# A change to a kernel

A Trainium2 kernel in raw Bass. Each change is traced through the code before it is run; then its result is given, and at the end why.

## The inputs

From the reference program:

~~~python
D_MODEL = 2048
BATCH = 1
SEQ = 512
DEPTH = 1
MEM_LEN = 256
MIX_W = D_MODEL
LRU_W = MIX_W // 4
LRU_BLOCKS = 4
LRU_CONV = 4
LRU_C = 8.0
ML_W = 3 * MIX_W // 8
ML_HEADS = 4
ML_DH = ML_W // ML_HEADS
ML_QKV_BLOCK = 4
ML_CONV = 4
ML_CHUNK = 128
MO_W = MIX_W - LRU_W - ML_W
MO_HEADS = 6
MO_DH = MO_W // MO_HEADS
MOBA_BLOCK = 256
MOBA_TOPK = 3
MOBA_Q_CHUNK = 16
XA_HEADS = 4
XA_DH = 128
XA_W = XA_HEADS * XA_DH
RMS_EPS = 1e-6
LN_EPS = 1e-5
NEG_INF = -1e30
SPLIT_SIZES = (LRU_W, LRU_W, ML_W, ML_W, ML_W, ML_HEADS, ML_HEADS, MO_W, MO_W, MO_W, MO_W)
IN_COLS = sum(SPLIT_SIZES)
SPLIT_POINTS = tuple(int(v) for v in np.cumsum(SPLIT_SIZES)[:-1])
N_MEM = 256
EPS = 1e-6
NEG = -1e30
POOL_WINDOWS = (2, 4, 8, 16)
POOL_GROUPS = 4
POOL_GW = D_MODEL // 8
POOL_W = POOL_GROUPS * POOL_GW
SWA_CONFIGS = ((128, 1), (512, 4), (2048, 16))
SWA_GROUPS = 3
SWA_HPG = 4
SWA_HEADS = SWA_GROUPS * SWA_HPG
HEAD_DIM = 128
SWA_QKV = SWA_HEADS * HEAD_DIM
BLK = 128
GLA_HEADS = 4
def setup_inputs(seed=0):
    out = dict(first_inputs(seed))
    for name, value in second_inputs(seed + 1).items():
        if name != "x":
            out[name + "_2"] = value
    return out
def setup_inputs(seed=0):
    import zlib
    import numpy as np
    out = dict(_drawn_inputs(seed))
    spreads = {}
    factors = {'lru_ba': 8.0,
     'lru_bx': 8.0,
     'ml_conv_b': 3.846,
     'ml_bi': 8.0,
     'ml_norm_g': 5.972,
     'xa_norm_g': 8.0,
     'mem_norm_g': 8.0,
     'g_mem_2': 8.0,
     'pool_scale_2': 21.849,
     'w_alpha_2': 4.757,
     'b_alpha_2': 8.0,
     'g_gla_2': 8.0,
     'w_br_swa_2': 3.183}
    for name, (base, spread) in spreads.items():
        noise = np.random.default_rng([zlib.crc32(name.encode()), seed]).standard_normal(out[name].shape)
        drawn = base * np.exp(spread * noise) if base else spread * noise
        out[name] = jnp.asarray(drawn.astype(out[name].dtype))
    for name, factor in factors.items():
        out[name] = (out[name] * factor).astype(out[name].dtype)
    return out
~~~

## The kernel

This version passes the check below. Parts that the changes do not touch are left out, as marked.

~~~python
from contextlib import ExitStack
import concourse.bass as bass
from concourse import mybir
ALU = mybir.AluOpType
ACT = mybir.ActivationFunctionType
AX = mybir.AxisListType.X
F32 = mybir.dt.float32
F32R = mybir.dt.float32r
U32 = mybir.dt.uint32
P = 128
T = 512
NT = T // P
D = 2048
KT = D // P
# ... lines 15 to 36 left out
M_REGION = 44480
PHASES = [("kv", 32, 2), ("lru", 16, 8), ("ml", 36, 18), ("moba", 48, 24), ("wout", 32, 16),
          ("xq", 8, 4), ("xwo", 8, 16), ("gv", 16, 2), ("gla", 32, 16), ("merge_g", 48, 32), ("swa", 80, 40),
          ("mem", 16, 8), ("merge_sm", 80, 64), ("pool", 32, 16), ("merge_p", 48, 32), ("wout2", 32, 16)]
H4, Q2 = {}, {}
# ... lines 42 to 48 left out
STACKS = [[("mix_norm_g", 16), ("xa_norm_g", 16), ("mem_norm_g", 16), ("final_norm_g", 16),
# ... lines 50 to 70 left out
class Events:
    def __init__(self, sem, names):
        self.sem, self.names = sem, names.split()
# ... lines 74 to 78 left out
        self.eng, self.sem, self.base, self.n = eng, sem, 0, 0
# ... lines 80 to 87 left out
        self.before = self.base + self.n
# ... lines 89 to 92 left out
def build(nc, a, out, stop=None):
    with ExitStack() as ctx:
# ... lines 95 to 100 left out
        def at(name, shape, offset, dt=F32):
            return nc.alloc_sbuf_tensor_at(name, shape, dt, offset=offset)
# ... lines 103 to 125 left out
        m_at = take(M_REGION)
        m_end = m_at + M_REGION
        raw = keep("raw", [P, RING, HALF])
        xy_at = take(KT * T * 4)
        xy = at("xy", [P, KT, T], xy_at)
# ... lines 131 to 136 left out
        ones = keep("ones", [P, P])
# ... lines 138 to 142 left out
        def col(name, k=0):
            return par[:, PARAM[name] + k:PARAM[name] + k + 1]
# ... lines 145 to 150 left out
        S = [psum(f"s{i}") for i in range(4)]
        TB = [psum("t0"), psum("t1")]
        def sem(name):
            return ctx.enter_context(nc.semaphore(name))
# ... lines 155 to 158 left out
        bank_free = [sem("bank_free0"), sem("bank_free1")]
# ... lines 160 to 170 left out
        x3_spill = nc.dram_tensor("x3_spill", (T, D), F32, kind="Internal").ap()
        def wait(eng, ev, name, task=0):
            eng.wait_ge(ev.sem, ev.value(name, task))
        pro = Region((m_at, m_end))
        mem_tok = pro("mem_tok", [P, 4, D])
        x_t = at("x_t", [P, KT, T], m_at)
        stack = [pro(f"stack{i}", [P, P]) for i in range(3)]
        lru_wa, lru_wx = pro("lru_wa", [P, 4, P]), pro("lru_wx", [P, 4, P])
        x_tok = at("x_tok", [P, NT, D], xy_at)
# ... lines 180 to 182 left out
        unread = at("unread", [P, D], kv1_at)
        r_diag = at("r_diag", [P, 8, P], kv2_at)
        x_n = [at(f"x_n{i}", [P, T], kv2_at + 4096 + 2048 * i) for i in range(2)]
        lru = Region((m_at, m_at + 32768))
        l_xp = lru("l_xp", [P, 3 + T])
        l_w = lru("l_w", [P, 2, P])
        l_xc, l_tr, l_ti, l_t, l_rd, l_q, l_a, l_s, l_h, l_tz, l_sz = [
            lru(f"l_{n}", [P, T]) for n in "xc tr ti t rd q a s h tz sz".split()]
        ml = Region((m_at, m_at + 27648), (m_at + 32768, m_end))
        mb = Region((m_at + 27648, m_at + 32768))
# ... lines 193 to 203 left out
        r_ig, r_f, r_b, r_r = [mr(f"r_{n}", [P, T]) for n in "ig f b r".split()]
# ... lines 205 to 207 left out
        mo = Region((m_at, m_end))
        a_v, a_q, a_k, a_vt, a_z = [mo(f"a_{n}", [P, T]) for n in "v q k vt z".split()]
# ... lines 210 to 212 left out
        nrm = Region((m_at, m_end))
        n_acc, n_sq, n_x0, n_x1, n_rstd, n_t0, n_t1 = [
            nrm(f"n_{n}", [P, T]) for n in "acc sq x0 x1 rstd t0 t1".split()]
        b_q = nrm("b_q", [P, T])
        b_st = [nrm(f"b_st{i}", [P, 12]) for i in range(2)]
        b_l = [nrm("b_l0", [P, 1024]), at("b_l1", [P, 1024], m_at + 8192)]
        b_pt = nrm("b_pt", [P, 1024])
# ... lines 220 to 230 stand in the diff
        g_kkt, g_at, g_mask = [gl(f"g_{n}", [P, NT, P]) for n in "kkt at mask".split()]
        g_keep = gl("g_keep", [P, T // 2])
        g_wh, g_wr = gl("g_wh", [96, P]), gl("g_wr", [96, P], F32R)
        g_st, g_dp = gl("g_st", [P, 3, GLA_DV]), gl("g_dp", [P, 4])
# ... lines 235 to 237 left out
        g_kt, g_kk, g_x, g_b, g_e, g_y, g_qt = [gl(f"g_{n}", [P, T]) for n in "kt kk x b e y qt".split()]
# ... lines 239 to 241 left out
        mg = Region((m_at + 32768, m_end))
        e_th, e_tmp = [mg("e_th0", [P, T]), mg("e_th1", [P, T])], mg("e_tmp", [P, T])
        yh = at("yh", [P, 8, T], m_at, F32R)
        yl = at("yl", [P, 8, T], m_at + 16384, F32R)
        y_f = at("y_f", [P, 8, T], m_at + 16384)
        sw = Region((m_at + 8192, m_at + 16384), (m_at + 24576, m_end), (kv1_at, kv1_at + 8192))
# ... lines 248 to 250 left out
        w_v, w_q, w_k, w_z = [sw(f"w_{n}", [P, T]) for n in "v q k z".split()]
# ... lines 252 to 257 left out
        po = Region((m_at + 32768, m_end), (kv1_at, kv1_at + 8192), (kv2_at, kv2_at + 8192))
# ... lines 259 to 270 left out
        mm = Region((m_at + 32768, m_end), (kv1_at, kv1_at + 8192))
        c_q, c_z0, c_z1 = [mm(f"c_{n}", [P, T]) for n in "q z0 z1".split()]
# ... lines 273 to 276 left out
        x3t = at("x3t", [P, NT, D], m_at)
        g_row = at("g_row", [P, D], m_at + 32768)
        y_tok = at("y_tok", [P, NT, D], xy_at)
# ... lines 280 to 291 left out
        def need(eng, s, n):
            if ready(n):
                eng.wait_ge(s, n)
        att_s, att_l, att_e, att_p, att_c = [sem(f"att_{n}") for n in
                                             "scores logits exps probs_t probs_copied".split()]
        att_o, att_ok, att_y, att_vt, att_vc = [sem(f"att_{n}") for n in
                                                        "out out_kept y v_t v_copied".split()]
        att_k, att_rc, att_w = [sem(f"att_{n}") for n in "k sums_inverted weighted".split()]
        norm_sum, norm_root, norm_t, norm_hi = [sem(f"norm_{n}") for n in "sum root t hi".split()]
# ... lines 301 to 304 left out
        in_ss, in_root, in_rec, in_diag, r_rows, r_mem_kept = [sem(f"in_{n}") for n in "ss root rec diag rows mem_kept".split()]
# ... lines 306 to 309 left out
        mlg_in, mlg_hi, mlg_ready, mlg_done = [sem(f"mlg_{n}") for n in "in hi ready done".split()]
# ... lines 311 to 317 left out
        gla_wh, gla_zp, gla_ln, gla_bc, gla_ex = [sem(f"gla_{n}") for n in "wh zp ln bc ex".split()]
        gla_w_hi, gla_w_split, mlg_split = sem("gla_w_hi"), sem("gla_w_split"), sem("mlg_split")
        gla_act = events("gla_act", "z0 z1 sq root hi0 hi1")
        gla_kkt_done, gla_qt = sem("gla_kkt_done"), sem("gla_qt")
        gla_dve = events("gla_dve", "kt kk at st o")
# ... lines 323 to 330 stand in the diff
        swa_act = events("swa_act", "e2 w z n0 n1 n2 n3 c0 c1 c2 c3")
        mem_act = events("mem_act", "z")
        moz_act = events("moz_act", "z")
# ... lines 334 to 337 left out
        pool_wh, pool_ph, pool_lo = [sem(f"pool_{n}") for n in "wh ph lo".split()]
        ml_gate, ml_conv, ml_var = events("ml_gate", "rows"), sem("ml_conv"), sem("ml_var")
        yh_f, yh_hi = [sem(n) for n in "yh_f yh_hi".split()]
        merged_done, lru_c, lru_lam = sem("merged_done"), sem("lru_c"), sem("lru_lam")
        n_x = [n_x0, n_x1]
        gate_rows, gate_sel = xy[:, 9, :], small[:, 40:48]
# ... lines 344 to 360 left out
        OUT_PARTS = [(t, c, c + n) for t, n in enumerate((1024, 1024, 1024, T)) for c in range(0, D, n)]
# ... lines 362 to 369 left out
        def decays(dec, r):
            return dec.rearrange("p (a r o) -> p r a o", r=2, o=1)[:, r].to_broadcast([P, 4, 64])
        named = {"mix_norm_g": a["mix_norm_g"][0], "xa_norm_g": a["xa_norm_g"][0],
                 "mem_norm_g": a["mem_norm_g"][0], "final_norm_g": a["final_norm_g"],
# ... lines 374 to 390 left out
        def _(sp):
            def half(b, j, src, n=P, ks=8, off=0, s=None):
                slot = j % RING
                if s is None:
                    need(sp, lo_done, th(b, j) - RING)
                dst = raw[:, slot, :].rearrange("p (k n) -> p k n", n=P)[:, off:off + ks, 0:n]
                sp.dma_start(dst, src.rearrange("(k p) n -> p k n", p=P)).then_inc(
# ... lines 398 to 409 left out
            def kv_rows(j):
                need(sp, lo_done, j + 1 - RING)
# ... lines 412 to 470 left out
            loop("xwo", 2, 4, xwo_loads)
# ... lines 472 to 481 left out
            def merge_loads(name, w_branch, branch):
                b0 = H4[name]
                def gate(b, j, n):
                    unit(b, j, w2, n * P + C_GATE + branch * D)
# ... lines 486 to 505 left out
            def merge_sm_loads(b, i):
                for t in range(4):
                    unit(b, 5 * t, w2, i * 4 * P + C_GATE + 1 * D + t * P)
                    unit(b, 5 * t + 2, w2, i * 4 * P + C_GATE + 3 * D + t * P)
# ... lines 510 to 530 left out
        def _(pool):
# ... lines 532 to 540 left out
            make(pool.memset(ones[:], 1.0))
# ... lines 542 to 558 left out
        def _(pe):
            def bank_wait(b, q):
                need(pe, bank_free[q % 2], b + q // 2)
            def accumulate(b, j, dst, kts, kk, hi, lo, cols, first, last, fresh=None, done=True, step=1, part=False):
                slot = j % RING
                pe.wait_ge(lo_done, th(b, j))
                for n, kt in enumerate(kts):
# ... lines 566 to 570 left out
                    for m, (w, x) in enumerate(((wh, hi), (wh, lo), (wl, hi))):
                        ins = pe.matmul(dst, w, x[:, kt, c0:c1], start=first and n == 0 and m == 0,
# ... lines 573 to 575 left out
            def unit(b, j, qb, q, cols=(0, T), fresh=None, among=None, behind={}):
                bank_wait(qb, q)
                dst = proj[q % 2][:, 0:cols[1] - cols[0]]
# ... lines 579 to 581 left out
                for k0, k1 in zip([0] + ends, ends):
                    accumulate(b, j + k0 // 8, dst, range(k0, k1), k0 % 8, ht_hi, ht_lo, cols, k0 == 0, k1 == 16, f,
# ... lines 584 to 588 left out
            def transposes(dst, srcs):
                for n, src in enumerate(srcs):
                    k, m = src.shape
                    ins = pe.transpose(dst[0:m, n * P:n * P + k], src, ident[0:k, 0:k])
                return ins
# ... lines 594 to 596 left out
            def params(dst, stacks):
                at_col = 0
                for s in stacks:
                    n = sum(x[1] for x in STACKS[s])
                    ins = pe.transpose(dst[:, at_col:at_col + n], stack[s][0:n, :], ident[0:n, 0:n])
                    at_col += n
                ins.then_inc(par_pe, 1)
            def mem_cols(x, k):
# ... lines 605 to 607 left out
                elif x:
# ... lines 609 to 687 left out
            def narrow(dst, w, n, fresh=None):
                for kt in range(KT):
                    if fresh is not None:
                        pe.wait_ge(ht_ready, fresh + kt + 1)
                    for m, x in enumerate((ht_hi, ht_lo)):
                        ins = pe.matmul(dst, w[:, kt * n:kt * n + P], x[:, kt, :], start=kt == 0 and m == 0,
# ... lines 694 to 698 left out
            for pr in range(ML_PAIRS):
# ... lines 700 to 725 left out
                def ml_o(x):
# ... lines 727 to 729 left out
                    elif x == 1:
# ... lines 731 to 734 left out
                def ml_rows(hh):
# ... lines 736 to 738 left out
                    elif pr:
# ... lines 740 to 742 left out
                    signal(pe.matmul(S[3][:], r_sel[0:36, h:h + 1].to_broadcast([36, P]), r_sp[0:36, :],
                                     start=True, stop=True), f"la{hh}")
                def ml_mask(hh):
                    wait(pe, ml_act, f"f{hh}", pr)
                    signal(pe.matmul(S[3][:].rearrange("p (c n) -> p c n", n=P), i_r[:],
                                     m_neg[:].rearrange("p (c n) -> p c n", c=1).to_broadcast([P, NT, P]),
                                     start=False, stop=True, skip_group_check=True), f"lb{hh}")
                def ml_scores(hh):
                    wait(pe, ml_dve, "k2", pr)
                    wait(pe, ml_act, "q2", pr)
                    for name, bank, parts in (("a", (S[0], S[2]), ((0, 0),)), ("b", (S[1], S[3]), ((1, 0), (3, 384))),
# ... lines 754 to 756 left out
                        elif hh and name == "b":
                            wait(pe, ml_act, "d1", pr)
                        elif hh:
                            wait(pe, ml_dve, "ot0", pr)
                        for kt, c0 in parts:
                            kk, qq = slice(kt * P, kt * P + P), slice(kt * P, T)
                            dst = bank[hh][:, c0:c0 + T - kt * P]
                            pe.matmul(dst, m_k[:, 2 * hh, kk], m_q[:, 3 * hh, qq], start=True, stop=False)
                            ins = pe.matmul(dst, m_k[:, 1, kk], m_q[:, 1 + hh, qq], start=False, stop=True)
# ... lines 766 to 810 left out
            def scores(n, q, k, geo, k0=None, all_taken=None):
                pe.wait_ge(att_ok, n + 1)
                for t, (b0, nb) in enumerate(geo):
                    if k0 is not None and t < NT - 1:
                        pe.wait_ge(att_k, k0 + t + 1)
                    elif k0 is not None:
# ... lines 817 to 881 left out
            def token_sums(count, acc, dst):
                pe.wait_ge(norm_acc, count)
                for t in range(NT):
                    ins = pe.matmul(dst[:, 4 * t:4 * t + 4], acc[:, t * P:(t + 1) * P], ones[:, 0:4], start=True, stop=True)
                ins.then_inc(norm_sum, 1)
            b, qb, wb = H4["xq"], Q2["xq"], H4["xwo"]
            def xa_scores(h):
                taken(qb, h)
                for x in range(2):
                    if h == 0:
                        pe.wait_ge(att_ok, A_XA + 1)
                    elif h == 2:
                        pe.wait_ge(yh_ready, YH_XA + 1)
                    elif h == 3:
# ... lines 896 to 923 left out
            def xwo_part(kt):
                for q in range(2):
                    if kt == 0:
                        bank_wait(Q2["xwo"], q)
# ... lines 928 to 948 left out
            xa_probs(3, range(2))
            xa_turn(3)
            xa_products(3, (2, 3))
# ... lines 952 to 970 stand in the diff
                    pe.wait_ge(ht_ready, HT_U + kt + 1)
                    wh, wl = [w[:, kt % RING, blk * T:blk * T + T] for w in (w_hi, w_lo)]
                    for m, (x, w) in enumerate(((ht_hi, wh), (ht_lo, wh), (ht_hi, wl))):
# ... lines 974 to 978 left out
            v_rows(0, 0, [0])
            v_rows(0, 1, [0])
            bank_wait(Q2["gv"], 0)
# ... lines 982 to 994 stand in the diff
            ins.then_inc(r_pe, 1)
            v_rows(1, 1, range(4))
            v_rows(1, 2, [0])
# ... lines 998 to 1220 left out
            def y2_rows(fb, t, kp):
# ... lines 1222 to 1231 left out
                elif kp == 7:
                    ins.then_inc(y2_pe, 1)
            for fb in range(4):
# ... lines 1235 to 1237 left out
                elif fb > 1:
# ... lines 1239 to 1249 left out
        def _(act):
            link = Chain(act, act_chain)
            last_half = NH
            def ahead(b, j, halves=2, extra=None):
                for d in range(halves):
# ... lines 1255 to 1261 left out
                    need(act, half_done, th(b, jj) - RING)
# ... lines 1263 to 1266 left out
            def phase_end():
                phase[0] += 1
                act.wait_ge(act_chain, link.base + link.n)
                act.sem_inc(act_phase, 1)
# ... lines 1271 to 1278 left out
            def mem_high(k):
                act.wait_ge(mem_t[0], k + 1)
                act.activation(ht_hi[:, k, 0:M], S[k % 2][:, 0:M], ACT.Copy, scale=col("mem_norm_g", k)).then_inc(mem_hi, 1)
            squared = [0]
            def in_square(n):
# ... lines 1284 to 1292 left out
                act.activation(unread[:], src, ACT.Square, accum_out=r_in[:, n:n + 1]).then_inc(in_ss, 1)
# ... lines 1294 to 1299 left out
            for kt in range(KT):
# ... lines 1301 to 1308 left out
                if kt == 11:
                    act.wait_ge(in_ss, 8)
                    act.activation(r_in, r_in, ACT.Sqrt, scale=1.0 / D, bias=eps_rms).then_inc(in_root, 1)
# ... lines 1312 to 1338 left out
            def squares(src, dst, n, gain=1.0, added=None):
                need(act, norm_acc, n if added is None else added)
                act.activation(dst, src, ACT.Square, scale=gain).then_inc(norm_sq, 1)
# ... lines 1342 to 1344 left out
            act.activation(lru_half_c, lru_half_c, ACT.Ln, bias=ones[:, 0:1]).then_inc(lru_lam, 1)
# ... lines 1346 to 1389 left out
            for pr in range(ML_PAIRS):
# ... lines 1391 to 1418 left out
                def ml_vt(x):
# ... lines 1420 to 1423 left out
                    elif x == 1:
# ... lines 1425 to 1429 left out
                def ml_oz(x):
# ... lines 1431 to 1436 left out
                    act.sem_inc(free, 1)
                def ml_z(x):
                    src, free = ml_in(6 + x)
                    signal(act.activation(xy[:, 4 + 3 * pr + x, :], src[:], ACT.Tanh, scale=0.5), f"z{x}")
# ... lines 1441 to 1459 left out
                if pr == 0:
# ... lines 1461 to 1465 left out
                    act.activation(r_b[0:4, :], r_b[0:4, :], ACT.Ln, bias=ones[0:4, 0:1]).then_inc(mlg_act.sem, 1)
# ... lines 1467 to 1506 left out
            def exps(n, st, l, geo, masked):
                offs = [sum(g[1] for g in geo[:t]) * P for t in range(NT)]
                for t, (b0, nb) in enumerate(geo):
                    act.wait_ge(att_l, n * 4 + t + 1)
                    lt = l[:, offs[t]:offs[t] + nb * P]
                    act.activation(lt, lt if masked else S[t][:, 0:nb * P], ACT.Exp, bias=st[:, t:t + 1],
                                   accum_out=st[:, 4 + t:5 + t]).then_inc(att_e, 1)
# ... lines 1514 to 1524 left out
            def y_highs(ks):
                for k in ks:
                    act.activation(ht_hi[:, k, :], xy[:, k, :], ACT.Copy).then_inc(norm_hi, 1)
# ... lines 1528 to 1565 left out
            def wout_iter(b, qb, i, x_back, begun=False, us=range(2)):
                for u in us:
# ... lines 1568 to 1573 left out
                    squares(xy[:, n, :], n_sq[:], n + Z_X1)
# ... lines 1575 to 1577 left out
            def x1_highs(ks):
                for k in ks:
                    act.activation(ht_hi[:, k, :], xy[:, k, :], ACT.Copy, scale=col("xa_norm_g", k)).then_inc(norm_hi, 1)
# ... lines 1581 to 1589 left out
            squares(xy[:, KT - 1, :], n_sq[:], Z_X1 + KT - 1)
            ahead(H4["xq"], 0)
            nt = {"rstd": n_rstd, "t": [n_t0, n_t1]}
# ... lines 1593 to 1596 left out
            def xa_exps(h, ts=range(NT)):
                st = b_st[h % 2]
                for t in ts:
                    act.wait_ge(att_l, (A_XA + h) * 4 + 2 * (t // 2) + 2)
                    act.activation(b_l[h % 2][:, t * M:(t + 1) * M], S[XA_SCORES[h][t // 2]][:, t % 2 * M:t % 2 * M + M],
                                   ACT.Exp, bias=st[:, t:t + 1], scale=x_r[:, t:t + 1], accum_out=st[:, 4 + t:5 + t]
# ... lines 1603 to 1610 left out
            def xa_weighted(h):
                weighted(A_XA + h, b_st[h % 2], b_l[h % 2], FULL)
            xa_query(0)
            ahead(H4["xq"], 2)
# ... lines 1615 to 1621 stand in the diff
            xa_weighted(0)
            xa_exps(1)
            xa_weighted(1)
            xa_copies(0, (0, 1))
# ... lines 1626 to 1638 left out
            xa_copies(2, (2, 3))
            xa_weighted(3)
            xa_copies(3, (0, 1))
            xa_high(2)
# ... lines 1643 to 1660 stand in the diff
                elif n == KT - 1:
# ... lines 1662 to 1684 stand in the diff
            act.activation(lr_w[:, 0:KT * 32].rearrange("p (k n) -> p k n", n=32)[:, :, 0:16], lr_raw[:], ACT.Copy
                           ).then_inc(lr_hi, 1)
            def wh_load(i):
                need(act, gla_w_split, i)
# ... lines 1689 to 1700 left out
                                   ).then_inc(gv_act, 1)
            for k in range(KT):
                ahead(H4["gv"], k + 2, 1)
                if k == KT - 2:
# ... lines 1705 to 1713 stand in the diff
                    unit_in(b, j + 1)
                    need(act, bank_free[1], q)
                    apart = name == "merge_p" and t == 0
                    act.activation(e_th[t % 2][:], (TB[1] if apart else proj[0])[:], ACT.Tanh, scale=0.5,
# ... lines 1718 to 1739 left out
            def gla_root(i):
                wait(act, gla_pe, "o", i)
                for p2 in range(4):
                    o = (S[0], TB[0])[p2 // 2][:, (p2 % 2) * 256:(p2 % 2) * 256 + 256]
                    ins = act.activation(y_f[:, 2 * i + 1, 0:256], o, ACT.Square, accum_out=g_sq[:, p2:p2 + 1])
# ... lines 1745 to 1752 left out
            def gla_logs(i):
                act.wait_ge(gla_zp, i + 1)
                link(act.activation(g_x[:], S[3][:], ACT.Identity, bias=col("b_alpha", i)))
# ... lines 1756 to 1759 left out
                act.activation(g_e[:], g_e[:], ACT.Ln, bias=ones[:, 0:1]).then_inc(gla_ln, 1)
# ... lines 1761 to 1809 left out
            def swa_exps(i, g):
                for t in range(NT):
# ... lines 1812 to 1820 left out
                    ins = act.activation(lt, lt, ACT.Exp, bias=top, accum_out=den)
# ... lines 1822 to 1841 left out
            def swa_kept(dst, src, g, scale=1.0):
                if g:
                    return act.activation(dst[:].rearrange("p (b c i) -> p b c i", b=4, c=4), classes(src[:]), ACT.Copy, scale=scale)
                return act.activation(dst[:], src[:], ACT.Copy, scale=scale)
# ... lines 1846 to 1902 left out
            def merge_sm_gate(b, qb, i, t, x):
                unit_in(b, 5 * t + 1 + 2 * x)
                need(act, bank_free[x], qb + 2 * t)
# ... lines 1906 to 1932 left out
            for g in range(POOL_GROUPS):
                for u in range(4):
# ... lines 1935 to 1940 left out
                    if u < 2:
# ... lines 1942 to 1946 left out
                        elif u:
# ... lines 1948 to 1959 left out
            act.sem_inc(bank_free[0], 1)
# ... lines 1961 to 1963 left out
            for k in range(KT):
# ... lines 1965 to 1968 left out
                act.activation(ht_hi[:, k, :], xy[:, k, :], ACT.Copy, scale=0.5).then_inc(norm_hi, 1)
            phase_end()
            act.dma_start(x3t[:], x3_spill.rearrange("(t p) d -> p t d", p=P)).then_inc(x3_in, 16)
            act.dma_start(g_row[:], a["g_post_2"][0:1, :].to_broadcast([P, D])).then_inc(g_row_in, 16)
            def y2_squares(fb, t):
                need(act, y2_act, 4 * fb + t)
                if t % 2 and fb < 3:
                    act.wait_ge(y2_dve, 4 * fb + t)
                elif t < NT - 1:
# ... lines 1978 to 1980 left out
                act.activation(dist[:], BANKS[fb % 2][t][:], ACT.Square, accum_out=y_ss[:, 4 * t + fb:4 * t + fb + 1]
                               ).then_inc(y2_act, 1)
            def y2_root(t):
                act.wait_ge(fin_ss, t + 1)
                act.activation(y_v[:, t:t + 1], y_v[:, t:t + 1], ACT.Sqrt, scale=1.0 / D, bias=eps_rms).then_inc(fin_root, 1)
# ... lines 1986 to 2003 left out
        def _(dve):
# ... lines 2005 to 2011 left out
            def phase_end():
                phase[0] += 1
                dve.wait_ge(dve_chain, link.base + link.n)
                dve.sem_inc(dve_phase, 1)
# ... lines 2016 to 2115 left out
            def lru_back(qb, i):
# ... lines 2117 to 2128 left out
                dve.scalar_tensor_tensor(xy[:, i, :], l_sz[:], 0.5, l_tr[:], MUL, MUL).then_inc(lru_dve.sem, 1)
# ... lines 2130 to 2141 left out
            def ml_blocks(pr):
                for m in range(3):
                    for x in range(3):
                        src = m_wd[:, m, 3 * pr + x:3 * pr + x + 1, :].to_broadcast([P, 32, 4])
# ... lines 2146 to 2168 left out
            for pr in range(ML_PAIRS):
# ... lines 2170 to 2178 left out
                def ml_conv_silu(x):
# ... lines 2180 to 2184 left out
                    conv(m_uc[:], m_up, lambda j: par[:, PARAM["ml_conv_w"] + 6 * j + k:PARAM["ml_conv_w"] + 6 * j + k + 1],
                         col("ml_conv_b", k)).then_inc(ml_conv, 1)
# ... lines 2187 to 2192 left out
                def ml_ot(x):
# ... lines 2194 to 2197 left out
                    elif x == 1:
# ... lines 2199 to 2247 left out
                def ml_z(x):
                    wait(dve, ml_act, f"z{x}", pr)
                    q = q0 + 6 + x
                    t = xy[:, 4 + 3 * pr + x, :]
# ... lines 2252 to 2255 left out
                if pr == 0:
                    wait(dve, mlg_act, "ln")
                    link(dve.scalar_tensor_tensor(r_f[0:4, :], r_f[0:4, :], 0.0, r_b[0:4, :], MIN, SUB))
                    for c in range(NT):
                        cc = slice(c * P, (c + 1) * P)
                        link(dve.tensor_tensor_scan(r_b[0:4, cc], ones[0:4, :], r_f[0:4, cc],
# ... lines 2262 to 2284 left out
                dve.sem_inc(ml_var, 1)
# ... lines 2286 to 2297 left out
                for x in range(3):
                    wait(dve, ml_pe, f"y{x}", pr)
                    t = xy[:, 4 + 3 * pr + x, :]
                    q = q0 + 6 + x
                    taken(qb, q)
                    ins = dve.scalar_tensor_tensor(t, S[x][:], col("ml_norm_g", 3 * pr + x), t, MUL, MUL)
# ... lines 2304 to 2308 left out
            def logits(n, st, l, geo, strip=None, slope=None, s0=0):
                offs = [sum(g[1] for g in geo[:t]) * P for t in range(NT)]
                for t, (b0, nb) in enumerate(geo):
# ... lines 2312 to 2318 left out
                    dve.tensor_reduce(st[:, t:t + 1], src, AX, MAX, negate=True).then_inc(att_l, 1)
# ... lines 2320 to 2328 left out
            dve.sem_inc(att_ok, 1)
            dve.sem_inc(att_y, 1)
# ... lines 2331 to 2335 left out
            def moba_gate(i):
                wait(dve, moz_act, "z", i)
                link(dve.scalar_tensor_tensor(a_z[:], a_z[:], 1.0, proj[1][:], ADD, MUL))
                dve.sem_inc(bank_free[1], 1)
            def moba_y(i):
                dve.wait_ge(att_o, i + 1)
                dve.scalar_tensor_tensor(xy[:, i + 10, :], a_z[:], 0.5, S[0][:], MUL, MUL).then_inc(att_y, 1)
                dve.wait_ge(att_y, i + 2)
                dve.sem_inc(att_ok, 1)
# ... lines 2345 to 2360 left out
            lows(xy, HT_Y, None, range(8))
            moba_gate(MO_HEADS - 1)
            lows(xy, HT_Y, None, range(8, KT - 1))
            moba_y(MO_HEADS - 1)
            lows(xy, HT_Y, None, range(KT - 1, KT))
# ... lines 2366 to 2368 left out
            def x1_tile(b, i, u):
# ... lines 2370 to 2372 left out
                dve.tensor_tensor(xy[:, n, :], proj[u][:], n_x[u][:], ADD).then_inc(bank_free[u], 1)
# ... lines 2374 to 2377 left out
            def x1_lows(ks):
                for k in ks:
                    dve.wait_ge(norm_hi, HT_X1 + k + 1)
                    dve.scalar_tensor_tensor(ht_lo[:, k, :], xy[:, k, :], col("xa_norm_g", k), ht_hi[:, k, :].bitcast(F32),
# ... lines 2382 to 2398 left out
            def xa_logits(h):
                st = b_st[h % 2]
                for x in range(2):
                    dve.wait_ge(att_s, (A_XA + h) * 4 + 2 * x + 2)
                    two = S[XA_SCORES[h][x]][:].rearrange("p (t n) -> p t n", n=M)
                    link(dve.tensor_reduce(st[:, 2 * x:2 * x + 2], two, AX, MAX, negate=True))
# ... lines 2405 to 2419 left out
            xa_inverted(3)
            xa_low(2)
            xa_low(3)
# ... lines 2423 to 2444 stand in the diff
                    dve.wait_ge(part_done, n // 2 + 1)
# ... lines 2446 to 2458 stand in the diff
            link(dve.reciprocal(ms, ms))
            for t in range(NT):
                dve.tensor_scalar(n_diag[:, t, :], ident[:], r_h2[:, t:t + 1], None, MUL).then_inc(h2_diag, 1)
# ... lines 2462 to 2480 left out
            t = [n_t0, n_t1]
            for k in range(KT):
                if k == KT - 2:
                    v_kept(0)
                dve.wait_ge(half_done, th(H4["gv"], k))
                if k >= 2:
                    dve.wait_ge(ht_ready, HT_H2 + k - 1)
# ... lines 2488 to 2493 stand in the diff
            link.inc(dve.tensor_copy(g_lr[0:32, :], TB[1][0:32, :]))
            link(dve.tensor_copy(g_lr[64:96, :], TB[1][0:32, :]))
            dve.tensor_tensor(g_lr[32:64, :], TB[1][0:32, :], g_lr[0:32, :].bitcast(F32), SUB).then_inc(glr_kept, 1)
            def w_split(i):
                dve.wait_ge(gla_w_hi, i + 1)
                need(dve, gla_zp, i)
                dve.tensor_tensor(g_wr[64:96, :], g_wh[64:96, :], g_wr[64:96, :].bitcast(F32), SUB).then_inc(gla_w_split, 1)
            w_split(0)
            def gla_gate(i, x):
                wait(dve, gla_act, f"z{x}", i)
                link(dve.scalar_tensor_tensor(g_z[:, x, :], g_z[:, x, :], 1.0, proj[x][:], ADD, MUL))
                dve.sem_inc(bank_free[x], 1)
# ... lines 2506 to 2521 left out
            def gla_tiles(i):
                wait(dve, gla_pe, "ot", i)
                for x in range(2):
                    dve.scalar_tensor_tensor(y_f[:, 2 * i + x, :], S[1 + x][:], col("g_gla", 2 * i + x), g_z[:, x, :],
# ... lines 2526 to 2530 left out
            def gla_decay(i):
# ... lines 2532 to 2538 left out
                dve.tensor_tensor(g_x[:].rearrange("p (c n) -> p c n", n=64), b8[:, :, 63:64].to_broadcast([P, 8, 64]),
                                  b8, SUB).then_inc(gla_bc, 1)
            gla_decay(0)
            for i in range(GLA_HEADS):
# ... lines 2543 to 2553 left out
                dve.sem_inc(bank_free[0], 1)
# ... lines 2555 to 2574 left out
                dve.sem_inc(bank_free[1], 1)
                link.inc(dve.tensor_copy(kx_odd, halves(g_kt[:])[1]))
                link(dve.tensor_tensor(kk_even, kx_even, decays(dec, 1), MUL))
                dve.sem_inc(gla_dve.sem, 1)
# ... lines 2579 to 2594 left out
            def merged(n, b, qb, t, first, j=None):
                unit_in(b, 4 + 3 * t if j is None else j)
                taken(qb, 2 * t)
                dst = xy[:, n, :] if first else e_tmp[:]
                src = proj[1] if j is None else TB[0]
                dve.scalar_tensor_tensor(dst, e_th[t % 2][:], 1.0, src[:], ADD, MUL).then_inc(bank_free[1], 1)
                if not first:
                    dve.wait_ge(bank_free[1], qb + t + 1)
                    link(dve.tensor_tensor(xy[:, n, :], xy[:, n, :], e_tmp[:], ADD))
# ... lines 2604 to 2622 left out
            link(dve.tensor_reduce(own, apart, AX, ADD))
# ... lines 2624 to 2632 left out
            link(dve.tensor_reduce(sums, apart.rearrange("p (n t) -> p n t", t=4), AX, ADD))
            link(dve.tensor_copy(w_fwd[:].rearrange("p (n b) -> p n b", b=4),
                                 sums.rearrange("p (n o) -> p n o", o=1).to_broadcast([P, 32, 4])))
            link(dve.tensor_copy(apart.rearrange("p (c s b) -> p c s b", s=8, c=4), ident[:].rearrange("p (s c b) -> p c s b", c=4, b=4)))
            link(dve.tensor_reduce(sums, apart.rearrange("p (n b) -> p n b", b=4), AX, ADD))
            link(dve.tensor_copy(w_bwd[:].rearrange("p (c t s) -> p c t s", c=4, t=4),
                                 sums.rearrange("p (c o s) -> p c o s", c=4, o=1).to_broadcast([P, 4, 4, 8])))
            link(dve.tensor_reduce(w_mod4, ident[:].rearrange("p (s b) -> p b s", b=4), AX, ADD))
            link(dve.tensor_reduce(w_sel[:, 0:16], ident[:].rearrange("p (n s) -> p n s", s=8), AX, ADD))
            link(dve.tensor_reduce(w_part8, w_sel[:, 0:16].rearrange("p (c t) -> p t c", t=4), AX, ADD))
# ... lines 2643 to 2651 left out
            def swa_logits(i, g):
                slope = swa_slopes[:, bass.ds(i + 4 * g, 1)]
                if g:
                    wait(dve, swa_pe, f"s{g}", i)
                    lt = w_l[:, SWA_COLS[g]:SWA_COLS[g + 1]].rearrange("p (b m) -> p b m", b=4)
                    strip = (w_strip4, w_strip16)[g - 1][:].rearrange("p (o m) -> p o m", o=1).to_broadcast([P, 4, P])
                    link(dve.scalar_tensor_tensor(lt, strip, slope, S[g][:].rearrange("p (b m) -> p b m", b=4), MUL, ADD))
                    dve.tensor_reduce(w_far[:, 8 * g - 8:8 * g - 4], lt, AX, MAX, negate=True).then_inc(swa_dve.sem, 1)
                    return
                for t, (b0, nb) in enumerate(WINDOW):
# ... lines 2662 to 2665 left out
                    dve.tensor_reduce(w_near[:, t:t + 1], lt, AX, MAX, negate=True).then_inc(swa_dve.sem, 1)
            def swa_shares(i):
                wait(dve, swa_act, "e2", i)
                dve.tensor_tensor(w_spread[:, 0:64].rearrange("p (t n) -> p t n", t=4),
                                  w_far.rearrange("p (o n) -> p o n", o=1).to_broadcast([P, 4, 16]),
                                  w_part8.rearrange("p (t o) -> p t o", o=1).to_broadcast([P, 4, 16]), MUL).then_inc(swa_dve.sem, 1)
                wait(dve, swa_pe, "natural", i)
                sel = w_sel[:].rearrange("p (n b) -> p n b", b=4)
                of4 = w_mod4.rearrange("p (o b) -> p o b", o=1).to_broadcast([P, 16, 4])
                link(dve.tensor_tensor(sel, S[3][:, 0:64].rearrange("p (n b) -> p n b", b=4), of4, MUL))
                link(dve.tensor_reduce(w_nat, sel, AX, ADD))
                nat = w_nat.rearrange("p (t g k) -> p k g t", g=2, k=2)
                top2 = w_top.rearrange("p (o t) -> p o t", o=1).to_broadcast([P, 2, 4])
# ... lines 2679 to 2686 left out
                link(dve.tensor_reduce(w_top, w_den.rearrange("p (g t) -> p t g", g=3), AX, ADD))
                link(dve.reciprocal(w_top, w_top))
                top3 = w_top.rearrange("p (o t) -> p o t", o=1).to_broadcast([P, 3, 4])
# ... lines 2690 to 2692 left out
                dve.tensor_tensor(w_spread[:, 64:96].rearrange("p (b n) -> p b n", b=4),
                                  w_a[:, 4:12].rearrange("p (o n) -> p o n", o=1).to_broadcast([P, 4, 8]),
                                  w_mod4.rearrange("p (b o) -> p b o", o=1).to_broadcast([P, 4, 8]), MUL).then_inc(swa_dve.sem, 1)
            def swa_classes(i):
                wait(dve, swa_pe, "back", i)
                sel = w_sel[:, 0:32].rearrange("p (n t) -> p n t", t=4)
                of8 = w_part8.rearrange("p (o t) -> p o t", o=1).to_broadcast([P, 8, 4])
                link(dve.tensor_tensor(sel, S[3][:, 64:96].rearrange("p (n t) -> p n t", t=4), of8, MUL))
                dve.tensor_reduce(w_ac, sel, AX, ADD).then_inc(swa_dve.sem, 1)
# ... lines 2702 to 2707 left out
            def swa_head(b, i, before):
# ... lines 2709 to 2717 left out
                dve.sem_inc(bank_free[1], 1)
# ... lines 2719 to 2726 left out
            def mem_y(i):
# ... lines 2728 to 2730 left out
                dve.sem_inc(att_ok, 1)
# ... lines 2732 to 2734 left out
            for i in range(MEM_HEADS):
# ... lines 2736 to 2739 left out
                dve.sem_inc(bank_free[1], 1)
# ... lines 2741 to 2749 left out
            with dve.Fori(0, 4) as i:
                link.enter(i, 8)
                b, qb = i * 5 + H4["merge_sm"], i * 8 + Q2["merge_sm"]
                for t in range(4):
                    n = i * 4 + t
                    for x in range(2):
# ... lines 2756 to 2762 left out
                        link(dve.tensor_tensor(xy[:, n, :], xy[:, n, :], e_tmp[:], ADD))
# ... lines 2764 to 2771 left out
            for g in range(POOL_GROUPS):
                w = 2 << g
                for x in range(2):
# ... lines 2775 to 2778 left out
                    while d < w:
                        dst = p_s[0] if src is not p_s[0] else p_s[1]
# ... lines 2781 to 2800 left out
                for x in range(2):
                    wait(dve, pool_act, f"z{x}", g)
                    link(dve.scalar_tensor_tensor(p_z[:], p_z[:], 1.0, proj[x][:], ADD, MUL))
                    dve.sem_inc(bank_free[x], 1)
# ... lines 2805 to 2824 left out
            dve.sem_inc(merged_done, 1)
            lows(xy, HT_MERGED, 0.5, range(6))
            merged(15, b, qb, 3, False, 11)
            dve.sem_inc(merged_done, 1)
# ... lines 2829 to 2844 left out
            for t in range(NT):
                dve.wait_ge(y2_act, 13 + t)
                dve.tensor_reduce(y_v[:, t:t + 1], y_ss[:, 4 * t:4 * t + 4], AX, ADD).then_inc(fin_ss, 1)
# ... lines 2848 to 2878 left out
~~~

## The check

Each version is built for the chip and then run in the instruction-level simulator with its race detector on. The run must end, and the outputs must be finite and agree with the reference within bounds. A version can fail by a data race, a semaphore race, a deadlock, NaN or inf, wrong values, a read of memory that it has not written, or a refusal by the build. The simulator fills memory that was never written with NaN and refuses most reads of bytes that still belong to an earlier tile. The race detector takes semaphore waits and drains, with what follows from them, as order. Queue order serves between TensorE's matmuls and transposes, except in the row-tile case below; on another engine it does not order a compute instruction's write after an earlier compute instruction's read, whatever the distance. It also counts as data races, when nothing orders them, two engines on one PSUM bank and 32-partition quadrant, reads included; two matmuls from different row tiles of one tiling mode into one bank and quadrant; and two Pool instructions in which different Q7 cores both read or both write the same 16 partitions, the cores being counted from each operand's start partition. A wait on an engine's compute instruction covers its earlier compute instructions. Most reads of SBUF or PSUM bytes last written under another tensor's name are refused, padding included.

## Change 1, to the kernel above

~~~diff
--- before.py
+++ after.py
@@ -220,11 +220,12 @@
         o_at = m_at + 13 * 2048 + 64
         behind_x3 = Region((o_at, m_end))
         o_hi, o_lo = behind_x3("o_hi", [P, 4, T], F32R), behind_x3("o_lo", [P, 4, T], F32R)
-        n_ss = behind_x3("n_ss", [P, 48])
-        gf_row = at("gf_row", [P, D], m_at)
+        x2_acc = at("x2_acc", [P, 2, T], m_at)
         lr_at = m_at + 7 * 2048
         lr_raw, lr_w = at("lr_raw", [P, KT, 16], lr_at), at("lr_w", [P, KT * 32 + 96], lr_at + 1024, F32R)
-        x3u = at("x3u", [P, NT, T], lr_at + 4096 + 64)
+        x2_q = [at(f"x2_q{i}", [P, 2, T], lr_at + 4096 + 64 + 4096 * i) for i in range(2)]
+        x3u = [at(f"x3u{i}", [P, T], lr_at + 4096 + 64 + 2048 * i) for i in range(2)]
+        x3v = [at(f"x3v{i}", [P, T], lr_at + 8192 + 64 + 2048 * i) for i in range(2)]
         n_diag = at("n_diag", [P, NT, P], o_at)
         g_vt = at("g_vt", [P, NT, GLA_HEADS * GLA_DV], xy_at)
         gl = Region((kv1_at, kv1_at + 8192), (m_at + 32768, m_end), (xy_at + 16384, xy_at + 32768))
@@ -323,8 +324,8 @@
         gla_yd = events("gla_yd", "y0 y1")
         lr_in, lr_hi, lr_ready, glr_done, glr_kept = [sem(n) for n in "lr_in lr_hi lr_ready glr_done glr_kept".split()]
         gv_done, gv_act, gv_dve = sem("gv_done"), sem("gv_act"), sem("gv_dve")
-        gf_in, x2_t, x2_sq, x2_sq3 = [sem(n) for n in "gf_in x2_t x2_sq x2_sq3".split()]
-        x3_kept, x3_out, x2_ms, x2_root = [sem(n) for n in "x3_kept x3_out x2_ms x2_root".split()]
+        x2_sq, x2_added, x2_sums = [sem(n) for n in "x2_sq x2_added x2_sums".split()]
+        x3_scale, x3_kept, x3_out, x2_ms, x2_root = [sem(n) for n in "x3_scale x3_kept x3_out x2_ms x2_root".split()]
         h2_diag, r_pe, r_kept = [sem(n) for n in "h2_diag r_pe r_kept".split()]
         swa_pe = events("swa_pe", "s00 s01 s02 s03 s1 s2 natural back p0 p1 p2 p3 o")
         swa_dve = events("swa_dve", "l00 l01 l02 l03 l1 l2 spread top shares shared back")
@@ -952,19 +953,10 @@
             pe.wait_ge(yh_ready, YH_XA + 3)
             xwo_part(2)
             xwo_part(3)
-            def x2_rows(g):
-                pe.wait_ge(bank_free[0], Q2["xwo"] + 2 * g + 2)
-                pe.wait_ge(bank_free[1], Q2["xwo"] + 2 * g + 2)
-                for t in range(NT):
-                    if g:
-                        pe.wait_ge(x3_kept, 4 * g - 3 + t)
-                    transposes(S[t], [xy[:, 4 * g + n, t * P:(t + 1) * P] for n in range(4)]).then_inc(x2_t, 1)
             for n in range(2, KT):
                 bank_wait(Q2["xwo"], n)
                 accumulate(H4["xwo"], n // 2, proj[n % 2][:], range(4), n % 2, o_hi, o_lo, (0, T), True, True,
                            None, done=n % 2 == 1, step=2)
-                if n in (4, 8, 12):
-                    x2_rows(n // 4 - 1)
             def v_rows(blk, t, kts):
                 for kt in kts:
                     pe.wait_ge(lo_done, th(H4["gv"], kt))
@@ -982,13 +974,16 @@
             v_rows(0, 2, [0])
             bank_wait(Q2["gv"], 1)
             v_rows(0, 3, [0])
-            x2_rows(3)
             for kt in range(1, 4):
                 for t in range(NT):
                     v_rows(0, t, [kt])
-            pe.wait_ge(x3_kept, 13)
+            pe.wait_ge(x2_added, KT)
+            for x in range(2):
+                for t in range(NT):
+                    ins = pe.matmul(S[3][:, 16 * x + 4 * t:16 * x + 4 * t + 4], x2_acc[:, x, t * P:(t + 1) * P], ones[:, 0:4],
+                                    start=True, stop=True)
+            ins.then_inc(x2_sums, 1)
             v_rows(1, 0, range(4))
-            pe.wait_ge(x3_kept, 16)
             pe.wait_ge(h2_diag, NT)
             for t in range(NT):
                 ins = pe.matmul(S[3][:, t * P:(t + 1) * P], ones[:], n_diag[:, t, :], start=True, stop=True)
@@ -1615,7 +1610,6 @@
             act.wait_ge(norm_sum, 1)
             act.activation(x_r, TB[1][:, 0:16].rearrange("p (t c) -> p t c", c=4)[:, :, 0], ACT.Sqrt, scale=1.0 / D,
                            bias=eps_rms).then_inc(norm_root, 1)
-            act.dma_start(gf_row[:], a["final_norm_g"].rearrange("(o d) -> o d", o=1).to_broadcast([P, D])).then_inc(gf_in, 16)
             xa_query(1)
             ahead(H4["xq"], 4)
             xa_exps(0)
@@ -1643,18 +1637,11 @@
             xa_copies(3, (2, 3))
             xa_high(3)
             act.dma_start(lr_raw[:], w2[:, C_GLR:C_GLR + 16].rearrange("(k p) n -> p k n", p=P)).then_inc(lr_in, 16)
-            def x2_square(g, t):
-                act.wait_ge(x2_t, 4 * g + t + 1)
-                need(act, x2_sq, 4 * g + t)
-                act.activation(n_t0[:], S[t][:], ACT.Square, accum_out=n_ss[:, 4 * t + g:4 * t + g + 1]).then_inc(x2_sq, 1)
-            def x3_square(g, t):
-                act.wait_ge(x3_kept, 4 * g + t + 1)
-                need(act, x2_sq3, 4 * g + t)
-                k = 16 + 4 * t + g
-                act.activation(n_t1[:], x3u[:, t, :], ACT.Square, accum_out=n_ss[:, k:k + 1]).then_inc(x2_sq3, 1)
-            def x3_store(g):
-                act.wait_ge(x3_kept, 4 * g + 4)
-                act.dma_start(x3_spill[:, g * T:g * T + T].rearrange("(t p) d -> p t d", p=P), x3u[:]).then_inc(x3_out, 16)
+            def x2_squares(n):
+                need(act, x2_added, n - 1)
+                dst = x2_q[n % 2] if n else x2_acc
+                act.activation(dst[:, 0, :], xy[:, n, :], ACT.Square).then_inc(x2_sq, 1)
+                act.activation(dst[:, 1, :], xy[:, n, :], ACT.Square, scale=col("final_norm_g", n)).then_inc(x2_sq, 1)
             for n in range(KT + 1):
                 if n % 2 == 0 and n < KT:
                     ahead(H4["xwo"], n // 2, 1)
@@ -1662,23 +1649,10 @@
                     ahead(H4["gv"], 0, 1)
                 elif n == KT:
                     ahead(H4["gv"], 1, 1)
-                g, s = (n - 5) // 4, (n - 5) % 4
-                if n >= 5 and s < 2:
-                    x2_square(g, 2 * s)
-                    x2_square(g, 2 * s + 1)
-                elif n >= 5:
-                    x3_square(g, 2 * s - 4)
-                    x3_square(g, 2 * s - 3)
-                    if s == 2:
-                        x3_store(g)
                 if n < KT:
                     act.wait_ge(bank_free[n % 2], Q2["xwo"] + n // 2 + 1)
                     act.activation(ht_hi[:, n, :], xy[:, n, :], ACT.Copy, scale=col("g_pre", n)).then_inc(norm_hi, 1)
-            for t in range(NT):
-                x2_square(3, t)
-            for t in range(NT):
-                x3_square(3, t)
-            x3_store(3)
+                    x2_squares(n)
             act.wait_ge(x2_ms, 1)
             act.activation(small[:, 40:48], small[:, 40:48], ACT.Sqrt).then_inc(x2_root, 1)
             act.wait_ge(lr_in, 16)
@@ -1705,9 +1679,13 @@
                     v_kept(0)
                 act.wait_ge(norm_t, KT + k + 1)
                 act.activation(ht_hi[:, k, :], nt["t"][k % 2][:], ACT.Copy).then_inc(norm_hi, 1)
+                act.wait_ge(x3_kept, k + 1)
+                for r in range(0, P, 32):
+                    act.dma_start(x3_spill[:, k * P + r:k * P + r + 32].rearrange("(b i) j -> i b j", i=32),
+                                  x3v[k % 2][r:r + 32, :].rearrange("p (b j) -> p b j", j=32)).then_inc(x3_out, 16)
             wh_high(0)
             v_kept(1)
-            act.wait_ge(x3_out, 64)
+            act.wait_ge(x3_out, 64 * KT)
             def merge(name, branch, parts=("first", "rest")):
                 b0, q0 = H4[name], Q2[name]
                 def gate(b, j, q, n, t):
@@ -2423,22 +2401,15 @@
             dve.sem_inc(att_ok, XA_HEADS)
             dve.sem_inc(yh_f, XA_HEADS)
             link.inc(dve.memset(lr_w[:, KT * 32:].bitcast(F32), 0.0))
-            dve.wait_ge(gf_in, 16)
-            def x3_rows(g, t):
-                dve.wait_ge(x2_sq, 4 * g + t + 1)
-                if g and t == 0:
-                    dve.wait_ge(x3_out, 16 * g)
-                    dve.wait_ge(x2_sq3, 4 * g)
-                dve.tensor_tensor(x3u[:, t, :], S[t][:], gf_row[:, g * T:g * T + T], MUL).then_inc(x3_kept, 1)
+            def x2_add(n):
+                dve.wait_ge(x2_sq, 2 * n + 2)
+                dve.wait_ge(x2_added, n)
+                dve.tensor_tensor(x2_acc[:], x2_acc[:], x2_q[n % 2][:], ADD).then_inc(x2_added, 1)
             def u_low(k):
                 dve.wait_ge(norm_hi, HT_U + k + 1)
                 dve.scalar_tensor_tensor(ht_lo[:, k, :], xy[:, k, :], col("g_pre", k), ht_hi[:, k, :].bitcast(F32),
                                          MUL, SUB).then_inc(ht_ready, 1)
             for n in range(KT):
-                g, s = (n - 5) // 4, (n - 5) % 4
-                if n >= 5 and s < 2:
-                    x3_rows(g, 2 * s)
-                    x3_rows(g, 2 * s + 1)
                 if n % 2:
                     unit_in(H4["xwo"], n // 2)
                 else:
@@ -2446,13 +2417,17 @@
                 dve.tensor_tensor(xy[:, n, :], proj[n % 2][:], xy[:, n, :], ADD).then_inc(bank_free[n % 2], 1)
                 if n:
                     u_low(n - 1)
-            for t in range(NT):
-                x3_rows(3, t)
+                if n == 2:
+                    dve.wait_ge(x2_sq, 2)
+                    dve.sem_inc(x2_added, 1)
+                elif n > 2:
+                    x2_add(n - 2)
             u_low(KT - 1)
-            dve.wait_ge(x2_sq3, 16)
+            x2_add(KT - 2)
+            x2_add(KT - 1)
+            dve.wait_ge(x2_sums, 1)
             ms = small[:, 40:48]
-            link(dve.tensor_reduce(ms, n_ss[:, 0:32].rearrange("p (t g) -> p t g", g=4), AX, ADD))
-            link(dve.tensor_scalar(ms, ms, 1.0 / D, None, MUL))
+            link(dve.tensor_scalar(ms, S[3][:, 0:32].rearrange("p (t c) -> p t c", c=4)[:, :, 0], 1.0 / D, None, MUL))
             link(dve.tensor_scalar(r_x3, r_x3, RMS_EPS, None, ADD))
             dve.scalar_tensor_tensor(r_h2, r_x3, RMS_EPS, r_h2, MUL, ADD).then_inc(x2_ms, 1)
             dve.wait_ge(x2_root, 1)
@@ -2488,6 +2463,11 @@
                 dve.scalar_tensor_tensor(t[k % 2][:], xy[:, k, :], col("g_pre", k), n_rstd[:], MUL, MUL).then_inc(norm_t, 1)
                 if k:
                     low(t, KT, HT_H2, k - 1)
+                dve.tensor_scalar(x3u[k % 2][:], xy[:, k, :], col("final_norm_g", k), None, MUL).then_inc(x3_scale, 1)
+                dve.wait_ge(x3_scale, k + 1)
+                if k > 1:
+                    dve.wait_ge(x3_out, 64 * k - 64)
+                dve.transpose(x3v[k % 2][:], x3u[k % 2][:]).then_inc(x3_kept, 1)
             low(t, KT, HT_H2, KT - 1)
             v_kept(1)
             dve.wait_ge(glr_done, 1)
~~~

### Trace

1. The hunks, in order.
   - Layout: `n_ss` and `gf_row` go. `x2_acc` [P,2,T] sits at m_at, `x2_q` (two of 4096 B) at lr_at+4160, `x3u` and `x3v` (two each of 2048 B) over the same range.
   - Semaphores: `gf_in`, `x2_t`, `x2_sq3` go; `x2_added`, `x2_sums`, `x3_scale` come.
   - PE: `x2_rows` (transposes into S[0..3]) goes; eight [P,4] matmuls into S[3] come; the `x3_kept` waits go.
   - ACT: the `gf_row` load, `x2_square`, `x3_square`, `x3_store` go; `x2_squares(n)` comes. The second norm loop issues four DMAs per k to `x3_spill`. The final wait becomes `64 * KT`.
   - DVE: `x3_rows` goes; `x2_add` comes; `ms` is read from S[3]; a scale and a 32×32 transpose per k come.

2. Addresses, relative to m_at. The seven `nrm` tiles end at 14336 = lr_at. `lr_raw` takes 14336..15360 and `lr_w` 2432 B, to 17792. `x2_q[0]` is 18496..22592 and `x2_q[1]` 22592..26688, which is `o_at`. `x3u` fills the first range and `x3v` the second. `x2_acc` 0..4096 covers `n_acc` and `n_sq`. No live neighbour is cut by size, and the total does not grow.

3. Are old users of these bytes finished? `x2_acc` is first written by ACT at n=0. ACT has waited `norm_sum` 1, so PE has read `n_acc`, and PE's own `norm_acc` wait covers DVE's reads of `n_sq`. `x2_q[1]` is written at n=1 over bytes of `b_l0` or `b_pt`. ACT first waits `bank_free[1]` at Q2["xwo"]+1, given by DVE after PE's output products, which follow PE's attention products. Both engines' earlier reads are thereby covered.

4. Accumulation counts. ACT raises `x2_sq` twice per n. n=0 writes `x2_acc`; n=1 writes `x2_q[1]`; n=2 writes `x2_q[0]` after `x2_added` 1. DVE at n=2 waits `x2_sq` 2 and raises `x2_added` to 1. At n=3 `x2_add(1)` waits `x2_sq` 4 and `x2_added` 1, then gives 2. ACT n=3 needs 2 before refilling `x2_q[1]`, which is exactly that read finished. At n=9 ACT needs 8, given by `x2_add(7)` in DVE's trip 9. At the end `x2_add(15)` gives 16 = KT. Does a cycle close? ACT issues the `norm_hi` copy for n before `x2_squares(n)`, so `u_low(n-1)` never waits on the blocked squares. No cycle.

5. Row sums. PE waits `x2_added` 16. This covers DVE's chain and ACT's squares, so earlier S readers are finished. Each matmul has K=128, M=128 tokens and N=4, F32 from SBUF, into S[3] columns 16x+4t; each is a single closed group, so clearing the bank's bits harms nothing. DVE waits `x2_sums`, then reads column 0 of each four as [P,8] in order x, t, the same order as the old `ms`. DVE reads S[3] before producing `h2_diag`, and PE waits `h2_diag` NT before rewriting S[3]. The bank is safe. Mean and gain-weighted mean match the old values.

6. Spill mapping. `x3u[k%2]` is feature by token. A block transpose gives x3v[32a+i, 32b+j] = feature 32a+j, token 32b+i; the Trainium skill says the VectorE transpose works in independent 32×32 blocks. The DMA with `r` = 32a maps partition i, b, j to row 32b+i and column kP+r+j. This is correct, and the old spill also held x2 times the gain without the root. The four destinations per k are disjoint. `final_norm_g` is in the parameter stacks, so `col` has a source.

7. `xy` and `g_vt`. `v_kept(0)` at k=14 writes over `xy`. DVE's new read of `xy[:, k, :]` is closed by its own wait `x3_scale` k+1; ACT has waited `x3_kept` 14 by then. Closed for both.

8. Reuse of `x3u[0]` at k=2 while the transpose of k=0 read it. DVE has no direct wait on `x3_kept`. ACT waits `x3_kept` 1 before its copy of k=1, and DVE's `low(..., 1)` at k=2 stands before the scale. The body of `low` is left out, but its purpose needs `ht_hi` of k=1, hence `norm_hi`. On that footing the order follows.

9. Reuse of `x3v[0]` at k=2. The question is whether `dve.wait_ge(x3_out, 64 * k - 64)` proves that the k=0 stores have finished reading it.
   - ACT at k=0 waits `x3_kept` 1 and issues four DMAs, each `.then_inc(x3_out, 16)`: 64 in all.
   - DVE at k=1 skips the wait, because `if k > 1`. It transposes into `x3v[1]` and gives `x3_kept` 2.
   - ACT at k=1 waits `norm_t`, then `x3_kept` 2, and issues four more DMAs on the same `x3_out`. None of these printed waits asks for `x3_out`.
   - DVE at k=2 waits `x3_out` 64. Eight DMAs can now be in flight, able to bring 128. Sixty-four can come partly from k=1, for example three complete stores of k=0 and one of k=1.

10. Does the queue order save it? All eight are issued by ACT. The Trainium skill states that completion is not FIFO per issuing engine, and that with two DMAs in flight on one semaphore a wait for the first one's total can pass on the later one's increments; it asks for one semaphore per in-flight slot. The wait is therefore one that different increments can meet. The middle trip k=8 waits 448 = 7×64 while stores of k=6 and k=7 can both be outstanding, so the fault repeats; k=15 waits 896 with k=13 and k=14 outstanding.

11. Does another printed wait force k=0's stores to land before k=1's are issued? ACT's printed waits in this loop concern `norm_t`, `x3_kept` and, through `ahead`, the weight ring; DVE's concern `half_done`, `ht_ready` and `norm_hi`. None depends on `x3_out`. In the removed code one store at a time was outstanding: `x3_store(g)` needed `x3_kept` 4g+4, which DVE gave only after `x3_out` 16g. That serialization is gone. The consequence is an overwrite of `x3v[0]` under a read, but the defect first shows in the semaphore itself.

12. The final `x3_out` wait of 64·16 = 1024 equals the total of all stores and is sound, so the later `x3t` load is ordered.

13. Ranking: layout, sums, accumulation and the transposed mapping hold. The fault is the two-deep store with a single counter, met at k=2 and on every later trip. The expected first report is a semaphore race on `x3_out`; a data race on `x3v` is the second reading of the same defect.

Verdict before the run: it fails with a semaphore race (chance of passing: 7 in 100).

### Result

The version failed with a semaphore race.

~~~text
SemaphoreRace: DVE (I-18641) waits for semaphore $213 x3_out >= 64, which can be met by Activation (I-15337) (incremented it to 16), Activation (I-15338) (incremented it to 32), Activation (I-15339) (incremented it to 48), Activation (I-15340) (incremented it to 64) and also by Activation (I-15347) (incremented it to 80), Activation (I-15348) (incremented it to 96), Activation (I-15349) (incremented it to 112), Activation (I-15350) (incremented it to 128): on hardware the wait may pass after either.
~~~

## Trying a fix

Steps 9 and 10 found this fault. The DVE wait for `x3_out` >= 64 is the k=2 one; Activation I-15337 to I-15340 are the k=0 stores, and I-15347 to I-15350 the k=1 stores. A repair must order the later four after the earlier 64 counts; an ACT wait does so without another semaphore.

~~~diff
--- before.py
+++ after.py
@@ -1681,4 +1681,5 @@
                 act.activation(ht_hi[:, k, :], nt["t"][k % 2][:], ACT.Copy).then_inc(norm_hi, 1)
                 act.wait_ge(x3_kept, k + 1)
+                need(act, x3_out, 64 * k)
                 for r in range(0, P, 32):
                     act.dma_start(x3_spill[:, k * P + r:k * P + r + 32].rearrange("(b i) j -> i b j", i=32),
~~~

Before the stores of k, ACT now sees all 64·k earlier counts, so those of k-1 come after the 64·k-64 counts that DVE awaits, and those of k follow that wait through `x3_kept`. ACT waits only for stores already issued, so no cycle arises, and the final 1024 stands. The two `x3v` slots remain. The main risk is a second fault hidden by the first, such as the reuse of `x3u`, which rests on the left-out body of `low`. Chance of passing: 80 in 100.

The patched version passed the check.

The pass confirms the cure of the race on `x3_out`, in the simulator only, as the patched version was not run on a chip. The patch adds more order than needed: stores of adjacent trips no longer overlap. "A repair must order" is too strong, since one semaphore per slot would also do. The forecast says the reuse of `x3u` "rests on the left-out body of `low`", but the printed wait `dve.wait_ge(x3_scale, k + 1)` covers it.

## Why change 1 failed

The deciding rule is on the Trainium skill's DMA page: completion is not FIFO per issuing engine, so while the stores of two slots can be in flight on one semaphore, a count equal to the first slot's total does not prove that the first slot's stores have landed. The page's remedy is one semaphore per in-flight slot. Before the change, the wait for 16g in `x3_rows` kept one store outstanding. A chip could be harmed: the transpose could overwrite bytes that a store is still reading. The page reports stale data on trn2 from the same counting; this kernel was not run on a chip.

The trace in hindsight. Steps 9 and 10 decided it, and the counts recompute: 64 at k=2, 448 at k=8, 896 at k=15, and 1024 at the end. Step 4 is too broad in "never waits on the blocked squares": `u_low(n-1)` needs the copy of n-1, queued on ACT behind `x2_squares(n-2)`. That needs `x2_added` n-3, given in DVE trip n-2 (for n of at least 4), so no cycle follows. Step 8 rested on the left-out body of `low`. The printed `dve.wait_ge(x3_scale, k + 1)` at k=1 already covers the transpose of k=0. Step 7 leans on `v_kept`, whose body is left out. Step 11's "None depends on `x3_out`" holds for the stores of k=0 and k=1 only: from k=2 on, `x3_kept` k+1 follows DVE's own `x3_out` wait, which the list of DVE's waits leaves out. Step 13's data race on `x3v` is the same defect, absent in the patched version, whose pass also settles the doubts on layout, sums and mapping for the simulator.

To carry over. When a change lets DMAs that raise one semaphore overlap, check each wait on it for increments that it does not count. Each of these must be ordered after the wait, or after the increments that the wait counts; otherwise they can meet the wait in the place of the counted ones. A semaphore per slot, or a wait before the later DMAs are issued, gives that order.
